# A change to a kernel

A Trainium2 kernel in Tile for eight cores. Each change is traced through the code before it is run; then its result is given, and at the end why.

## The inputs

From the reference program:

~~~python
D_MODEL = 1024
BATCH = 1
SEQ = 1024
DEPTH = 1
ATTN_HEADS = 8
ATTN_HEAD_DIM = 64
ATTN_V_DIM = 2 * ATTN_HEAD_DIM
ATTN_WIDTH = ATTN_HEADS * 2 * ATTN_HEAD_DIM
Q_BLOCK = 128
CONV_WIDTH = 512
CONV_K = 3
POOL_WINDOWS = (2, 4, 8, 16)
POOL_GROUP = 128
POOL_WIDTH = POOL_GROUP * len(POOL_WINDOWS)
N_BRANCH = 3
D_FF = -(-8 * D_MODEL // (3 * 256)) * 256
EPS = 1e-6
OFF_Q = 0
OFF_K = OFF_Q + ATTN_WIDTH
OFF_V = OFF_K + ATTN_WIDTH
OFF_CB = OFF_V + ATTN_WIDTH
OFF_CC = OFF_CB + CONV_WIDTH
OFF_CH = OFF_CC + CONV_WIDTH
OFF_POOL = OFF_CH + CONV_WIDTH
OFF_GATE = OFF_POOL + POOL_WIDTH
IN_COLS = OFF_GATE + N_BRANCH * D_MODEL
kernel_name = "hybrid_diffattn_conv_pool_gated"
_drawn_inputs = setup_float32
def setup_float32(seed: int = 0) -> dict:
    key = jax.random.key(0)
    ks = jax.random.split(key, 24)
    f32 = jnp.float32
    nrm = lambda k, shape, fan_in: jax.random.normal(k, shape, f32) * fan_in ** -0.5
    gain = lambda k, shape: 1.0 + 0.02 * jax.random.normal(k, shape, f32)
    L, D = DEPTH, D_MODEL
    return {
        "x": jax.random.normal(ks[0], (BATCH, SEQ, D), f32),
        "g_pre_mix": gain(ks[1], (L, D)),
        "w_in": nrm(ks[2], (L, D, IN_COLS), D),
        "b_gate": 0.02 * jax.random.normal(ks[3], (L, N_BRANCH * D), f32),
        "lambda_q1": 0.1 * jax.random.normal(ks[4], (L, ATTN_HEAD_DIM), f32),
        "lambda_k1": 0.1 * jax.random.normal(ks[5], (L, ATTN_HEAD_DIM), f32),
        "lambda_q2": 0.1 * jax.random.normal(ks[6], (L, ATTN_HEAD_DIM), f32),
        "lambda_k2": 0.1 * jax.random.normal(ks[7], (L, ATTN_HEAD_DIM), f32),
        "subln_g": gain(ks[8], (L, ATTN_V_DIM)),
        "w_attn_proj": nrm(ks[9], (L, ATTN_WIDTH, D), ATTN_WIDTH),
        "conv_w": nrm(ks[10], (L, CONV_K, CONV_WIDTH), CONV_K),
        "w_conv_proj": nrm(ks[11], (L, CONV_WIDTH, D), CONV_WIDTH),
        "pool_w": nrm(ks[12], (L, len(POOL_WINDOWS), POOL_GROUP, POOL_GROUP), POOL_GROUP),
        "pool_scale": 1.0 + 0.1 * jax.random.normal(ks[13], (L, POOL_WIDTH), f32),
        "w_pool_proj": nrm(ks[14], (L, POOL_WIDTH, D), POOL_WIDTH),
        "w_out": nrm(ks[15], (L, D, D), D),
        "g_post_mix": gain(ks[16], (L, D)),
        "g_pre_ffn": gain(ks[17], (L, D)),
        "w_gate_up": nrm(ks[18], (L, D, 2 * D_FF), D),
        "w_down": nrm(ks[19], (L, D_FF, D), D_FF),
        "g_post_ffn": gain(ks[20], (L, D)),
    }
def setup_float32(seed=0):
    import zlib
    import numpy as np
    out = dict(_drawn_inputs(seed))
    spreads = {}
    factors = {'b_gate': 8.0,
     'lambda_k1': 4.161,
     'lambda_q2': 4.429,
     'subln_g': 6.254,
     'g_post_mix': 3.472,
     'g_pre_ffn': 3.462,
     'g_post_ffn': 18.538,
     'pool_scale': 2.692}
    for name, (base, spread) in spreads.items():
        noise = np.random.default_rng([zlib.crc32(name.encode()), seed]).standard_normal(out[name].shape)
        drawn = base * np.exp(spread * noise) if base else spread * noise
        out[name] = __import__('jax').numpy.asarray(drawn.astype(out[name].dtype))
    for name, factor in factors.items():
        out[name] = (out[name] * factor).astype(out[name].dtype)
    return out
def setup_inputs():
    return {k: jnp.asarray(v).astype(jnp.bfloat16) for k, v in setup_float32(0).items()}
~~~

## The kernel

This version passes the check below.

~~~python
import numpy as np
from concourse import mybir
import concourse.bass as bass
from concourse.libnrt import PhysicalAddress, get_dma_mask_from_physical, logical_to_physical_core_id
BF = mybir.dt.bfloat16
F32 = mybir.dt.float32
AF = mybir.ActivationFunctionType
ALU = mybir.AluOpType
AX = mybir.AxisListType
ET = mybir.EngineType
G8 = [list(range(8))]
EPS = 1e-6
NEG = -30000.0
OFF_Q, OFF_K, OFF_V = 0, 1024, 2048
OFF_CB, OFF_CC, OFF_CH, OFF_POOL, OFF_GATE = 3072, 3584, 4096, 4608, 5120
DFF = 2816
KB = 1024
PIECES = ((0, 384), (384, 256), (640, 256), (896, 128))
def input_shard_spec():
    return {}
def _bands():
    bf = mybir.dt.np(BF)
    t = np.zeros((8, 128, 8, 128), np.float64)
    a = np.arange(128)
    dist = a[None, :] - a[:, None]
    for r in range(8):
        w = 2 ** (r // 2 + 1)
        t[r, :, 0] = dist == 1
        t[r, :, 1] = dist == 2
        t[r, :, 2] = dist + 128 == 1
        t[r, :, 3] = dist + 128 == 2
        t[r, :, 4] = ((dist >= 0) & (dist < w)) / w - (dist == 0)
        t[r, :, 5] = (dist + 128 < w) / w
        first = ((dist >= 0) & (dist < w)) / np.minimum(a + 1, w)[None, :] - (dist == 0)
        t[r, :, 6] = first.astype(bf).astype(np.float64)
        t[r, :, 7] = first - t[r, :, 6]
    return t.astype(bf)
def kernel(tc, ins, outs):
    nc = tc.nc
    out = outs[0]
    sync, act, dve, pool, pe = nc.sync, nc.scalar, nc.vector, nc.gpsimd, nc.tensor
    btab = nc.inline_tensor(_bands(), name="band_table")
    w_in = ins["w_in"][0]
    x_in = ins["x"][0]
    pid = sync.partition_id()
    with (
        tc.sbuf_pool(name="big", bufs=1) as big,
        tc.sbuf_pool(name="mix", bufs=1) as mix,
        tc.sbuf_pool(name="con", bufs=1) as con,
        tc.sbuf_pool(name="tmp", bufs=2) as tmp,
        tc.psum_pool(name="ps", bufs=1) as psp,
        tc.manual_schedule(),
    ):
        def bt(shape, dt, name, off):
            return big.tile(shape, dt, name=name, offset=off)
        def mt(shape, dt, name, off, **kw):
            return mix.tile(shape, dt, name=name, offset=off, **kw)
        def ps1(shape=(128, 512), dt=F32):
            return psp.tile(list(shape), dt, name="b1", tag="b1", bufs=4)
        def pso(dt=F32):
            return ps1((128, 128), dt)[:]
        def ps2():
            return psp.tile([128, 1024], F32, name="b2", tag="b2", bufs=2)
        xsh = [bt([128, 4, 1024], BF, f"xs{h}", 8 * h * KB) for h in range(2)]
        xs = lambda i: xsh[i // 4][:, i % 4, :]
        xT = bt([128, 8, 1024], BF, "xT", 16 * KB)
        wi = bt([128, 8, 1024], BF, "wi", 32 * KB)
        wap = bt([128, 8, 1024], BF, "wap", 48 * KB)
        wcp = bt([128, 4, 1024], BF, "wcp", 64 * KB)
        wpp = bt([128, 4, 1024], BF, "wpp", 72 * KB)
        wo = bt([128, 8, 1024], BF, "wo", 80 * KB)
        guf = [bt([128, 8, 2, 512], BF, f"gu{b}", (96 + 16 * b) * KB) for b in range(3)]
        T = 144
        def ld_x(i):
            sync.dma_start(out=xs(i), in_=x_in[i * 128:(i + 1) * 128, :])
        def ld_w(dst0, n, src0, mul):
            sync.dma_start(
                out=wi[:, :, dst0:dst0 + n],
                in_=w_in[:, bass.ds(pid * mul + src0, n)].rearrange("(k p) n -> p k n", p=128),
            )
        quad = con.tile([128, 128], F32, name="quad")
        rows = con.tile([32, 128], BF, name="rows")
        R_GPRE, R_GFFN, R_PSC, R_BG, R_SUB, R_LAM = 0, 8, 16, 20, 23, 24
        pool.memset(rows[:], 0.0)
        ident = con.tile([128, 128], BF, name="ident")
        maskn = con.tile([128, 128], BF, name="maskn")
        pool.memset(ident[:], 0.0)
        pool.affine_select(out=ident[:], in_=ident[:], compare_op=ALU.not_equal, fill=1.0,
                           base=0, pattern=[[-1, 128]], channel_multiplier=1)
        ones = con.tile([128, 128], F32, name="ones")
        pool.memset(ones[:], 1.0)
        pool.memset(maskn[:], 0.0)
        pool.affine_select(out=maskn[:], in_=maskn[:], compare_op=ALU.is_ge, fill=NEG,
                           base=0, pattern=[[-1, 128]], channel_multiplier=1)
        mhalf = con.tile([128, 1], F32, name="mhalf")
        pool.memset(mhalf[:], -0.5)
        epst = con.tile([128, 1], F32, name="epst")
        pool.memset(epst[:], EPS)
        pool.memset(quad[:], 0.0)
        for k in range(-3, 4):
            pool.affine_select(out=quad[:], in_=quad[:], compare_op=ALU.not_equal, fill=1.0,
                               base=32 * k, pattern=[[-1, 128]], channel_multiplier=1)
        def row(r, src, n=1, w=128):
            sync.dma_start(out=rows[r:r + n, 0:w], in_=src)
        vec = lambda nm: ins[nm][0].rearrange("(c p) -> c p", p=128)
        ld_x(0)
        row(R_GPRE, vec("g_pre_mix"), 8)
        for i in range(1, 4):
            ld_x(i)
        ld_w(0, 128, OFF_Q, 128)
        ld_w(128, 128, OFF_K, 128)
        row(R_SUB, ins["subln_g"][0:1, :])
        row(R_BG, ins["b_gate"][0][bass.ds(pid * 384, 384)].rearrange("(c p) -> c p", p=128), 3)
        ld_w(256, 128, OFF_V, 128)
        row(R_LAM, ins["lambda_q1"][0:1, :], 1, 64)
        row(R_LAM + 1, ins["lambda_k1"][0:1, :], 1, 64)
        ld_x(4)
        row(R_LAM + 2, ins["lambda_q2"][0:1, :], 1, 64)
        row(R_LAM + 3, ins["lambda_k2"][0:1, :], 1, 64)
        ld_x(5)
        row(R_PSC, vec("pool_scale"), 4)
        row(R_GFFN, vec("g_pre_ffn"), 8)
        ld_x(6)
        ld_x(7)
        ld_w(384, 64, OFF_CB, 64)
        ld_w(448, 64, OFF_POOL, 64)
        ld_w(512, 64, OFF_CC, 64)
        ld_w(576, 64, OFF_CH, 64)
        cwb = con.tile([128, 3, 64], BF, name="cwb")
        sync.dma_start(out=cwb[:], in_=ins["conv_w"][0:1, :, bass.ds(pid * 64, 64)].to_broadcast([128, 3, 64]))
        ld_w(640, 384, OFF_GATE, 384)
        bands = mt([128, 8, 128], BF, "bands", 23 * KB)
        sync.dma_start(out=bands[:], in_=btab[bass.ds(pid, 1), :, :, :].rearrange("o p a b -> (o p) a b"))
        xown = con.tile([128, 1024], BF, name="xown")
        gpm = con.tile([128, 1024], BF, name="gpm")
        gpf = con.tile([128, 256], BF, name="gpf")
        poolw = mt([128, 4, 128], BF, "poolw", 25 * KB)
        sync.dma_start(out=xown[:], in_=x_in[bass.ds(pid * 128, 128), :])
        sync.dma_start(out=poolw[:], in_=ins["pool_w"][0].rearrange("g c d -> c g d"))
        sync.dma_start(out=wcp[:], in_=ins["w_conv_proj"][0].rearrange("(k p) n -> p k n", p=128))
        sync.dma_start(out=wpp[:], in_=ins["w_pool_proj"][0].rearrange("(k p) n -> p k n", p=128))
        for nm_, t_ in (("w_attn_proj", wap), ("w_out", wo)):
            for hf_ in range(2):
                sync.dma_start(out=t_[:, hf_ * 4:(hf_ + 1) * 4, :],
                               in_=ins[nm_][0][hf_ * 512:(hf_ + 1) * 512, :].rearrange("(k p) n -> p k n", p=128))
        sync.dma_start(out=gpm[:], in_=ins["g_post_mix"][0:1, :].to_broadcast([128, 1024]))
        for q in range(4):
            sync.dma_start(out=gpf[q * 32:(q + 1) * 32, :], in_=ins["g_post_ffn"][0:1, q * 256:(q + 1) * 256].to_broadcast([32, 256]))
        wgu = ins["w_gate_up"][0]
        def ld_gu(t, b):
            n = min(512, DFF - b * 512)
            for u in range(2):
                sync.dma_start(out=t[:, :, u, :n],
                               in_=wgu[:, u * DFF + b * 512:u * DFF + b * 512 + n].rearrange("(k p) n -> p k n", p=128))
        for b in range(3):
            ld_gu(guf[b], b)
        def rstd_of(dst, ss):
            pool.tensor_scalar(out=dst, in0=ss, scalar1=EPS, scalar2=None, op0=ALU.add)
            pool.tensor_tensor(out=dst, in0=dst, in1=mhalf[:].to_broadcast(list(dst.shape)), op=ALU.pow)
        cols = con.tile([128, 32], F32, name="cols")
        gpre = cols[:, R_GPRE:R_GPRE + 8]
        gffn = cols[:, R_GFFN:R_GFFN + 8]
        psc = cols[:, R_PSC:R_PSC + 4]
        bgh = con.tile([128, 3], F32, name="bgh")
        subs = con.tile([128, 1], F32, name="subs")
        nlam = con.tile([128, 1], F32, name="nlam")
        gprec = con.tile([128, 8], F32, name="gprec")
        def warm(cnt, one=False):
            p = ps1() if one else ps2()
            for n in range(cnt):
                pe.matmul(p[:, 0:128], ident[:], maskn[:], start=True, stop=True)
        def small_g():
            p = psp.tile([128, 2048], BF, name="b2", tag="b2", bufs=2)
            pe.transpose(p[:, 0:8], rows[0:8, :], ident[0:8, 0:8])
            dve.tensor_copy(out=gprec[:], in_=p[:, 0:8])
        lp = con.tile([64, 2], F32, name="lp")
        def small_rest():
            p = ps1((128, 32), BF)
            pe.transpose(p[:], rows[:], ident[0:32, 0:32])
            dve.tensor_copy(out=cols[:], in_=p[:])
            for j in range(2):
                pool.tensor_tensor(out=lp[:, j:j + 1], in0=cols[0:64, R_LAM + 2 * j:R_LAM + 2 * j + 1],
                                   in1=cols[0:64, R_LAM + 2 * j + 1:R_LAM + 2 * j + 2], op=ALU.mult)
        def small_lam():
            p = ps1((128, 2))
            pe.matmul(p[:], ones[0:64, :], lp[:], start=True, stop=True)
            lexp = con.tile([128, 2], F32, name="lexp")
            act.activation(out=lexp[:], in_=p[:], func=AF.Exp)
            dve.scalar_tensor_tensor(out=nlam[:], in0=lexp[:, 1:2], scalar=-0.2, in1=lexp[:, 0:1], op0=ALU.add, op1=ALU.subtract)
            dve.tensor_scalar(out=subs[:], in0=cols[:, R_SUB:R_SUB + 1], scalar1=0.8, scalar2=None, op0=ALU.mult)
            dve.tensor_scalar(out=bgh[:], in0=cols[:, R_BG:R_BG + 3], scalar1=0.5, scalar2=None, op0=ALU.mult)
        xss = con.tile([128, 8], F32, name="xss")
        xr = con.tile([128, 8], F32, name="xr")
        Rb = bt([128, 512], F32, "Rb", 4 * KB)
        dg = bt([128, 4, 128], F32, "dg", 6 * KB)
        def junk_of(eng, w=1024):
            n = "ja" if eng is act else "jd"
            return tmp.tile([128, 1024], BF, name=n, tag=n, bufs=1)[:, :w]
        def sq(i, eng):
            junk = junk_of(eng)
            if eng is act:
                act.activation(out=junk, in_=xs(i), func=AF.Square, scale=1.0 / 32, accum_out=xss[:, i:i + 1])
            else:
                dve.scalar_tensor_tensor(out=junk, in0=xs(i), scalar=1.0 / 1024, in1=xs(i),
                                         op0=ALU.mult, op1=ALU.mult, accum_out=xss[:, i:i + 1])
        def rs4(h):
            s = slice(4 * h, 4 * h + 4)
            rstd_of(xr[:, s], xss[:, s])
        def xfirst():
            pts = [ps1((128, 1024), BF) for _ in range(4)]
            for i in range(4):
                for c in range(8):
                    pe.transpose(pts[c // 2][:, (c % 2) * 512 + i * 128:(c % 2) * 512 + (i + 1) * 128], xs(i)[:, c * 128:(c + 1) * 128], ident[:])
                sq(i, dve if i % 2 else act)
            rs4(0)
            for c in (0, 4, 1, 5, 2, 6, 3, 7):
                src = pts[c // 2][:, (c % 2) * 512:(c % 2) * 512 + 512]
                if c < 4:
                    dve.tensor_scalar(out=xT[:, c, 0:512], in0=src, scalar1=gprec[:, c:c + 1], scalar2=None, op0=ALU.mult)
                else:
                    act.activation(out=xT[:, c, 0:512], in_=src, func=AF.Copy, scale=gprec[:, c:c + 1])
        def rmm():
            for i in range(4):
                dve.tensor_scalar(out=dg[:, i, :], in0=ident[:], scalar1=xr[:, i:i + 1], scalar2=None, op0=ALU.mult)
            p = ps1()
            for i in range(4):
                pe.matmul(p[:, i * 128:(i + 1) * 128], ones[:], dg[:, i, :], start=True, stop=True)
            act.copy(out=Rb[:], in_=p[:])
        def xnorm1():
            rs4(1)
        def xscale1():
            for i in range(4, 8):
                dve.tensor_scalar(out=xs(i), in0=xs(i), scalar1=xr[:, i:i + 1], scalar2=None, op0=ALU.mult)
        def xtrans1(c0, c1):
            for c in range(c0, c1, 2):
                pt = ps1((128, 1024), BF)
                for cc_ in range(2):
                    for j in range(4):
                        pe.transpose(pt[:, (4 * cc_ + j) * 128:(4 * cc_ + j + 1) * 128], xsh[1][:, j, (c + cc_) * 128:(c + cc_ + 1) * 128], ident[:])
                for cc_ in range(2):
                    d = xT[:, c + cc_, 512:1024]
                    sr = pt[:, cc_ * 512:(cc_ + 1) * 512]
                    if c % 4 == 0:
                        dve.tensor_scalar(out=d, in0=sr, scalar1=gprec[:, c + cc_:c + cc_ + 1], scalar2=None, op0=ALU.mult)
                    else:
                        act.activation(out=d, in_=sr, func=AF.Copy, scale=gprec[:, c + cc_:c + cc_ + 1])
        qT = bt([128, 1024], BF, "qT", (T + 0) * KB)
        kT = bt([128, 1024], BF, "kT", (T + 2) * KB)
        V = bt([128, 8, 128], BF, "V", (T + 4) * KB)
        def proj_T(col, h):
            p = ps1()
            for n, k in enumerate((0, 4, 1, 5, 2, 6, 3, 7)):
                pe.matmul(p[:], wi[:, k, col:col + 128], xT[:, k, h * 512:(h + 1) * 512], start=(n == 0), stop=(n == 7))
            return p
        def qk(h, col, dst):
            p = proj_T(col, h)
            d = dst[:, h * 512:(h + 1) * 512]
            if h == 0:
                return lambda: dve.scalar_tensor_tensor(out=d, in0=p[:], scalar=1.0 if col else 0.125, in1=Rb[:], op0=ALU.mult, op1=ALU.mult)
            if col:
                dve.tensor_copy(out=d, in_=p[:])
            else:
                act.activation(out=d, in_=p[:], func=AF.Copy, scale=0.125)
        def v_(h):
            p = ps1()
            for j in range(4):
                s = 4 * h + j
                for k in range(8):
                    pe.matmul(p[:, j * 128:(j + 1) * 128], xT[:, k, s * 128:(s + 1) * 128], wi[:, k, 256:384],
                              start=(k == 0), stop=(k == 7))
            if h:
                act.copy(out=V[:, 4:8, :], in_=p[:].rearrange("p (a b) -> p a b", a=4))
            else:
                for j in range(4):
                    act.activation(out=V[:, j, :], in_=p[:, j * 128:(j + 1) * 128], func=AF.Copy, scale=xr[:, j:j + 1])
        GP = bt([128, 8, 128], BF, "GP", 0)
        Uc = bt([128, 8, 64], F32, "Uc", 2 * KB)
        UW = bt([128, 3, 8, 64], BF, "UW", 8 * KB)
        cps = bt([128, 8, 128], BF, "cps", 11 * KB)
        def cp(h, b):
            p = ps1()
            for j in range(2):
                s = 4 * h + 2 * b + j
                for k in range(8):
                    pe.matmul(p[:, j * 256:(j + 1) * 256], xT[:, k, s * 128:(s + 1) * 128], wi[:, k, 384:640],
                              start=(k == 0), stop=(k == 7))
            hc = tmp.tile([128, 2, 64], F32, name="hc")
            s0 = 4 * h + 2 * b
            pv = p[:].rearrange("p (a b) -> p a b", a=2)
            if h:
                act.copy(out=GP[:, s0:s0 + 2, :], in_=pv[:, :, 0:128])
                act.copy(out=hc[:], in_=pv[:, :, 192:256])
                dve.tensor_tensor(out=Uc[:, s0:s0 + 2, :], in0=pv[:, :, 128:192], in1=hc[:], op=ALU.mult)
            else:
                for j in range(2):
                    r = xr[:, s0 + j:s0 + j + 1]
                    act.activation(out=GP[:, s0 + j, :], in_=pv[:, j, 0:128], func=AF.Copy, scale=r)
                    act.activation(out=hc[:, j, :], in_=pv[:, j, 192:256], func=AF.Copy, scale=r)
                for j in range(2):
                    r = xr[:, s0 + j:s0 + j + 1]
                    dve.scalar_tensor_tensor(out=Uc[:, s0 + j, :], in0=pv[:, j, 128:192], scalar=r, in1=hc[:, j, :],
                                             op0=ALU.mult, op1=ALU.mult)
        def taps():
            for j in range(3):
                pool.tensor_tensor(out=UW[:, j], in0=Uc[:], in1=cwb[:, j:j + 1, :].to_broadcast([128, 8, 64]), op=ALU.mult)
        def convpool():
            f = lambda t: t.rearrange("p a b -> p (a b)")
            p = ps1()
            pe.matmul(p[:], ident[:], f(UW[:, 2]), start=True, stop=False)
            pe.matmul(p[:], bands[:, 0, :], f(UW[:, 1]), start=False, stop=False)
            pe.matmul(p[:], bands[:, 1, :], f(UW[:, 0]), start=False, stop=False)
            pe.matmul(p[:, 64:], bands[:, 2, :], f(UW[:, 1, 0:7]), start=False, stop=False)
            pe.matmul(p[:, 64:], bands[:, 3, :], f(UW[:, 0, 0:7]), start=False, stop=True)
            dve.tensor_tensor(out=cps[:, :, 0:64], in0=p[:].rearrange("p (a b) -> p a b", a=8), in1=GP[:, :, 0:64], op=ALU.mult)
            p = ps1()
            pe.matmul(p[:, 0:64], bands[:, 6, :], GP[:, 0, 64:128], start=True, stop=False)
            pe.matmul(p[:, 0:64], bands[:, 7, :], GP[:, 0, 64:128], start=False, stop=True)
            p3 = p[:].rearrange("p (a b) -> p a b", a=8)
            pe.matmul(p3[:, 1:8, :], bands[:, 4, :], GP[:, 1:8, 64:128], start=True, stop=False)
            pe.matmul(p3[:, 1:8, :], bands[:, 5, :], GP[:, 0:7, 64:128], start=False, stop=True)
            act.copy(out=cps[:, :, 64:128], in_=p3)
        ats = bt([128, 8, 128], BF, "ats", (T + 14) * KB)
        atr = mt([128, 8, 128], BF, "atr", 13 * KB)
        cpr = mt([128, 2, 512], BF, "cpr", 15 * KB)
        gts = mt([128, 3, 8, 128], BF, "gts", 0)
        gtr = mt([128, 24, 128], BF, "gtr", 17 * KB)
        def gate(h, g):
            p = proj_T(640 + g * 128, h)
            t = tmp.tile([128, 512], F32, name="gt", tag="f32s", bufs=2)
            if h == 0:
                dve.tensor_tensor(out=t[:], in0=p[:], in1=Rb[:], op=ALU.mult)
            act.activation(out=t[:], in_=p[:] if h else t[:], func=AF.Tanh, scale=0.5, bias=bgh[:, g:g + 1])
            fins.append(lambda: dve.tensor_scalar(out=gts[:, g, 4 * h:4 * h + 4, :].rearrange("p a b -> p (a b)"), in0=t[:],
                                                  scalar1=0.5, scalar2=0.5, op0=ALU.mult, op1=ALU.add))
        fins = []
        def fin():
            for f in fins:
                f()
            fins.clear()
        st_ = {}
        def S(i):
            W = (i + 1) * 128
            if i < 4:
                s = ps2()
                sc = [s[:, 0:W], s[:, 512:512 + W]]
            else:
                sc = [ps2()[:, 0:W] for _ in range(2)]
            for c in range(2):
                for n0 in range(0, W, 512):
                    n = min(512, W - n0)
                    pe.matmul(sc[c][:, n0:n0 + n], qT[c * 64:(c + 1) * 64, i * 128:W], kT[c * 64:(c + 1) * 64, n0:n0 + n],
                              start=True, stop=(n0 + n < W))
            for c in range(2):
                pe.matmul(sc[c][:, i * 128:W], ident[:], maskn[:], start=False, stop=True)
            nm = tmp.tile([128, 2], F32, name="nm")
            ll = tmp.tile([128, 2], F32, name="ll")
            if i < 4:
                dve.tensor_reduce(out=nm[:], in_=s[:].rearrange("p (c w) -> p c w", c=2)[:, :, 0:W], axis=AX.X, op=ALU.max, negate=True)
            Ps = []
            for c in range(2):
                if i >= 4:
                    dve.tensor_reduce(out=nm[:, c:c + 1], in_=sc[c], axis=AX.X, op=ALU.max, negate=True)
                P = big.tile([128, 1024], BF, name=f"P{c}", tag=f"P{c}", offset=(T + 6 + 4 * c) * KB, bufs=2)
                act.activation(out=P[:, :W], in_=sc[c], func=AF.Exp, bias=nm[:, c:c + 1], accum_out=ll[:, c:c + 1])
                Ps.append(P)
            st_[i] = (Ps, ll)
        def DD(i):
            Ps, ll = st_[i]
            W = (i + 1) * 128
            rr = tmp.tile([128, 1], F32, name="rr")
            dve.reciprocal(out=rr[:], in_=ll[:, 1:2])
            cf = tmp.tile([128, 1], F32, name="cf")
            dve.tensor_scalar(out=cf[:], in0=ll[:, 0:1], scalar1=rr[:], scalar2=nlam[:], op0=ALU.mult, op1=ALU.mult)
            dve.scalar_tensor_tensor(out=Ps[0][:, :W], in0=Ps[1][:, :W], scalar=cf[:], in1=Ps[0][:, :W], op0=ALU.mult, op1=ALU.add)
            le = tmp.tile([128, 1], F32, name="le", tag="le", bufs=4)
            pool.tensor_scalar(out=le[:], in0=ll[:, 0:1], scalar1=ll[:, 0:1], scalar2=EPS, op0=ALU.mult, op1=ALU.mult)
            st_[i] = (Ps[0], le)
        def PT(i):
            Pd, le = st_[i]
            PTt = mix.tile([128, 8, 128], BF, name="PT", tag="PT", offset=6 * KB, bufs=2)
            st_[i] = (PTt, le)
            p = ps1((128, 1024), BF)
            for j in range(i + 1):
                pe.transpose(p[:, j * 128:(j + 1) * 128], Pd[:, j * 128:(j + 1) * 128], ident[:])
            d = PTt[:].rearrange("p a b -> p (a b)")
            W = (i + 1) * 128
            if i in (2, 4, 5):
                act.copy(out=d[:, :W], in_=p[:, :W])
            else:
                dve.tensor_copy(out=d[:, :W], in_=p[:, :W])
        def PV(i):
            PTt, le = st_[i]
            o = pso()
            for j in range(i + 1):
                pe.matmul(o, PTt[:, j, :], V[:, j, :], start=(j == 0), stop=(j == i))
            oj = tmp.tile([128, 128], F32, name="oj")
            oc = tmp.tile([128, 128], F32, name="oc")
            dve.tensor_copy(out=oc[:], in_=o)
            os_ = tmp.tile([128, 1], F32, name="os")
            orr = tmp.tile([128, 1], F32, name="orr")
            act.activation(out=oj[:], in_=oc[:], func=AF.Square, scale=float(128 ** -0.5), accum_out=os_[:])
            pool.tensor_tensor(out=orr[:], in0=os_[:], in1=le[:], op=ALU.add)
            pool.tensor_tensor(out=orr[:], in0=orr[:], in1=mhalf[:], op=ALU.pow)
            st_[i] = (oc[:], orr)
        def yn(i):
            o, orr = st_[i]
            y = tmp.tile([128, 128], BF, name="y")
            dve.tensor_scalar(out=y[:], in0=o, scalar1=orr[:], scalar2=None, op0=ALU.mult)
            st_[i] = y
        def Y(i):
            yt = pso(BF)
            pe.transpose(yt, st_[i][:], ident[:])
            act.activation(out=ats[:, i, :], in_=yt, func=AF.Copy, scale=subs[:])
        st = con.tile([128, 16], F32, name="st")
        cc2 = mt([128, 4, 128], BF, "cc2", 10 * KB)
        pp2 = mt([128, 4, 128], BF, "pp2", 11 * KB)
        pq = mt([128, 4, 128], BF, "pq", 12 * KB)
        v3 = lambda t: t.rearrange("p (a b) -> p a b", b=128)
        m1 = mt([128, 1024], F32, "m1", 23 * KB)
        m2 = mt([128, 1024], F32, "m2", 0)
        mT = mt([128, 8, 128], BF, "mT", 4 * KB)
        def projD(wt, yt, nk, use, two=False, hs=(0, 1)):
            for h in hs:
                p = ps2()[:, 0:512] if two else ps1()
                for d in range(4):
                    for k in range(nk):
                        pe.matmul(p[:, d * 128:(d + 1) * 128], wt[:, k, (4 * h + d) * 128:(4 * h + d + 1) * 128], yt[:, k, :],
                                  start=(k == 0), stop=(k == nk - 1))
                use(h, p)
        def cptrans():
            for dst, lo in ((pp2, 64), (cc2, 0)):
                p = ps1((128, 512), BF)
                for j in range(4):
                    pe.transpose(p[:, j * 128:(j + 1) * 128], cpr[:, lo // 64, j * 128:(j + 1) * 128], ident[:])
                if lo:
                    act.copy(out=dst[:].rearrange("p a b -> p (a b)"), in_=p[:])
                else:
                    dve.tensor_copy(out=dst[:].rearrange("p a b -> p (a b)"), in_=p[:])
            p = ps1()
            for g in range(4):
                pe.matmul(p[:, g * 128:(g + 1) * 128], poolw[:, g, :], pp2[:, g, :], start=True, stop=True)
            dve.tensor_tensor(out=pq[:], in0=v3(p[:]), in1=psc.rearrange("p (a o) -> p a o", o=1).to_broadcast([128, 4, 128]), op=ALU.mult)
        def cproj(h):
            def use(h, p):
                dve.tensor_tensor(out=v3(m1[:])[:, 4 * h:4 * h + 4], in0=v3(p[:]), in1=gtr[:, 8 + 4 * h:12 + 4 * h, :], op=ALU.mult)
            projD(wcp, cc2, 4, use, hs=(h,))
        def pproj(h):
            def use(h, p):
                sl = slice(512 * h, 512 * h + 512)
                dve.tensor_tensor(out=v3(m2[:])[:, 4 * h:4 * h + 4], in0=v3(p[:]), in1=gtr[:, 16 + 4 * h:20 + 4 * h, :], op=ALU.mult)
                pool.tensor_tensor(out=m1[:, sl], in0=m1[:, sl], in1=m2[:, sl], op=ALU.add)
            projD(wpp, pq, 4, use, hs=(h,))
        with tc.collective(replica_groups=G8, shared_outs=[cpr[:], atr[:], gtr[:]], sems=3) as cc:
            warm(18)
            small_g()
            xfirst()
            fq = qk(0, 0, qT)
            rmm()
            sq(4, dve)
            sq(5, dve)
            fq()
            sq(6, act)
            qk(0, 128, kT)()
            sq(7, act)
            small_rest()
            v_(0)
            xnorm1()
            small_lam()
            S(0); xscale1(); S(1); DD(0)
            cp(0, 0); PT(0); xtrans1(0, 4); DD(1); cp(0, 1); PV(0)
            S(2); yn(0); xtrans1(4, 8); PT(1); DD(2); qk(1, 0, qT); Y(0); PV(1)
            act.activation(out=junk_of(act), in_=xown[:], func=AF.Square, scale=1.0 / 32, accum_out=st[:, 0:1])
            S(3); yn(1); qk(1, 128, kT); PT(2); DD(3); v_(1); Y(1); PV(2)
            S(7); yn(2); cp(1, 0); PT(3); cp(1, 1); taps(); DD(7); Y(2); PV(3)
            S(6); yn(3); gate(0, 0); PT(7); DD(6); fin(); convpool(); Y(3); PV(7)
            inc = cc.remote_dma_broadcast_einops(cpr[:].rearrange("p t (r c) -> p t r c", r=8), cps[:].rearrange("p s (t c) -> p s t c", t=2),
                                                 remote_sem=cc.sems[0], rearrange="R p S t c -> S p t R c")
            cc.wait_inc(cc.sems[0], inc, acquire=[cpr[:]])
            S(5); yn(7); gate(0, 1); PT(6); DD(5); gate(0, 2); Y(7); PV(6)
            S(4); yn(6); fin(); gate(1, 0); PT(5); DD(4); gate(1, 1); Y(6); PV(5)
            yn(5); fin(); PT(4); gate(1, 2); PV(4); Y(5); fin(); cptrans()
            inc = cc.remote_dma_broadcast_einops(gtr[:].rearrange("p (r g) c -> p r g c", g=3), gts[:], remote_sem=cc.sems[2], rearrange="R p g S c -> S p R g c")
            cc.wait_inc(cc.sems[2], inc, acquire=[gtr[:]])
            yn(4); Y(4)
            gul = [bt([128, 8, 2, 512 if b < 2 else 256], BF, f"gu{3 + b}", 16 * b * KB) for b in range(3)]
            act.copy(out=gul[0][0:1, 0, 0, 0:1], in_=ats[0:1, 4, 0:1])
            inc = cc.remote_dma_broadcast_einops(atr[:], ats[:], remote_sem=cc.sems[1], rearrange="R p S c -> S p R c")
            cc.wait_inc(cc.sems[1], inc, acquire=[atr[:]])
            cproj(0)
            cproj(1)
            pproj(0)
            pproj(1)
        for b in range(3):
            ld_gu(gul[b], 3 + b)
        gus = guf + gul
        wd = [bt([128, 4, 1024], BF, f"wd{k}", (48 + 8 * k) * KB) for k in (2, 3, 0, 1)]
        wd.append(bt([128, 4, 1024], BF, "wd4", 80 * KB))
        wd.append(bt([128, 2, 1024], BF, "wd5", 88 * KB))
        for k in range(6):
            n = 4 if k < 5 else 2
            sync.dma_start(out=wd[k][:], in_=ins["w_down"][0][k * 512:k * 512 + n * 128, :].rearrange("(k p) n -> p k n", p=128))
        def use(h, p):
            for q in range(2):
                g = slice(4 * h + 2 * q, 4 * h + 2 * q + 2)
                dve.tensor_tensor(out=v3(m2[:])[:, g], in0=v3(p)[:, 2 * q:2 * q + 2], in1=gtr[:, g, :], op=ALU.mult)
            for q in range(2):
                s = slice(512 * h + 256 * q, 512 * h + 256 * q + 256)
                g = slice(4 * h + 2 * q, 4 * h + 2 * q + 2)
                dve.tensor_tensor(out=mT[:, g, :].rearrange("p a b -> p (a b)"), in0=m1[:, s], in1=m2[:, s], op=ALU.add)
        projD(wap, atr, 8, use, True, hs=(0,))
        projD(wap, atr, 8, use, True, hs=(1,))
        mg = mt([128, 1024], BF, "mg", 10 * KB)
        hT = mt([128, 8, 128], BF, "hT", 8 * KB)
        sx = con.tile([128, 3, 4], F32, name="sx")
        sm = con.tile([128, 4], F32, name="sm")
        D1 = mt([128, 128], BF, "D1", 6 * KB)
        dr = mt([128, 128], F32, "dr", 6 * KB + 512)
        R2 = mt([128, 128], F32, "R2", 7 * KB)
        hTn = mt([128, 8, 128], BF, "hTn", 13 * KB)
        NP = len(PIECES)
        wops = [None] * NP
        def wout(n, k0=0, k1=8):
            lo, w = PIECES[n]
            if k0 == 0:
                wops[n] = ps1()
            for k in range(k0, k1):
                pe.matmul(wops[n][:, :w], mT[:, k, :], wo[:, k, lo:lo + w], start=(k == 0), stop=(k == 7))
        def wsq(n):
            lo, w = PIECES[n]
            act.activation(out=junk_of(act, w), in_=wops[n][:, :w], func=AF.Square, scale=1.0 / 32, accum_out=sx[:, 0, n:n + 1])
        def wmg(n):
            lo, w = PIECES[n]
            dve.tensor_tensor(out=mg[:, lo:lo + w], in0=wops[n][:, :w], in1=gpm[:, lo:lo + w], op=ALU.mult)
        def wxg(n):
            lo, w = PIECES[n]
            s = slice(lo, lo + w)
            dve.scalar_tensor_tensor(out=junk_of(dve, w), in0=mg[:, s], scalar=2.0 / 1024, in1=xown[:, s], op0=ALU.mult, op1=ALU.mult,
                                     accum_out=sx[:, 2, n:n + 1])
        def wsm(n):
            lo, w = PIECES[n]
            act.activation(out=junk_of(act, w), in_=mg[:, lo:lo + w], func=AF.Square, scale=1.0 / 32, accum_out=sx[:, 1, n:n + 1])
        pool.tensor_scalar(out=st[:, 0:1], in0=st[:, 0:1], scalar1=EPS, scalar2=None, op0=ALU.add)
        wout(0, 0, 4)
        wout(1, 0, 4)
        wout(0, 4, 8)
        wsq(0); wmg(0); wxg(0)
        wout(1, 4, 8)
        wsq(1); wmg(1); wsm(0); wxg(1)
        wout(2)
        wsq(2); wmg(2); wsm(1); wxg(2)
        dve.tensor_reduce(out=sm[:, 0:1], in_=sx[:, 0, 0:3], axis=AX.X, op=ALU.add)
        dve.tensor_scalar(out=sm[:, 0:1], in0=sm[:, 0:1], scalar1=EPS, scalar2=None, op0=ALU.add)
        wout(3)
        hps = [psp.tile([128, 1024], F32, name="b2", tag="b2", bufs=2) for _ in range(2)]
        hp = lambda c: hps[c // 4][:, (c % 4) // 2 * 512 + (c % 2) * 128:(c % 4) // 2 * 512 + (c % 2) * 128 + 128]
        for c in range(8):
            pe.matmul(hp(c), xown[:, c * 128:(c + 1) * 128], ident[:], start=(c % 2 == 0), stop=False)
        wsq(3)
        pool.tensor_tensor(out=st[:, 1:2], in0=sm[:, 0:1], in1=sx[:, 0, 3:4], op=ALU.add)
        pool.tensor_tensor(out=st[:, 2:3], in0=st[:, 1:2], in1=mhalf[:], op=ALU.pow)
        r1 = st[:, 2:3]
        wmg(3)
        wsm(2)
        wxg(3)
        warm(8, True)
        dve.tensor_scalar(out=D1[:], in0=ident[:], scalar1=r1, scalar2=None, op0=ALU.mult)
        for c in range(8):
            pe.matmul(hp(c), mg[:, c * 128:(c + 1) * 128], D1[:], start=False, stop=(c % 2 == 1))
        wsm(3)
        for c in range(0, 8, 2):
            pt = hps[c // 4][:, (c % 4) // 2 * 512:(c % 4) // 2 * 512 + 256]
            if c % 4:
                for j in range(2):
                    act.activation(out=hT[:, c + j, :], in_=pt[:, j * 128:(j + 1) * 128], func=AF.Copy, scale=gffn[:, c + j:c + j + 1])
            else:
                dve.tensor_tensor(out=hT[:, c:c + 2, :], in0=v3(pt), op=ALU.mult,
                                  in1=gffn[:, c:c + 2].rearrange("p (a o) -> p a o", o=1).to_broadcast([128, 2, 128]))
        dve.reciprocal(out=st[:, 3:4], in_=st[:, 1:2])
        dve.tensor_reduce(out=sm[:, 1:3], in_=sx[:, 1:3, :], axis=AX.X, op=ALU.add)
        dve.tensor_scalar(out=st[:, 5:6], in0=sm[:, 1:2], scalar1=st[:, 3:4], scalar2=st[:, 0:1], op0=ALU.mult, op1=ALU.add)
        dve.tensor_scalar(out=st[:, 6:7], in0=sm[:, 2:3], scalar1=r1, scalar2=st[:, 5:6], op0=ALU.mult, op1=ALU.add)
        pool.tensor_tensor(out=st[:, 4:5], in0=st[:, 6:7], in1=mhalf[:], op=ALU.pow)
        r2 = st[:, 4:5]
        dve.tensor_scalar(out=dr[:], in0=ident[:], scalar1=r2, scalar2=None, op0=ALU.mult)
        xm4 = mt([128, 4, 256], F32, "xm4", 23 * KB)
        def resid(n):
            g, q = n // 4, n % 4
            gs, qs = slice(g * 32, (g + 1) * 32), slice(q * 256, (q + 1) * 256)
            dve.scalar_tensor_tensor(out=xm4[q * 32:(q + 1) * 32, g, :], in0=mg[gs, qs], scalar=r1[gs], in1=xown[gs, qs], op0=ALU.mult, op1=ALU.add)
        hf = mt([128, 22, 128], BF, "hf", 17 * KB)
        for b in range(6):
            nb = 4 if b < 5 else 2
            pgu = []
            rh = hTn if b else hT
            for u in range(2):
                if b == 0 and u:
                    p = ps1()
                    pe.matmul(p[:, 0:128], ones[:], dr[:], start=True, stop=True)
                    act.copy(out=R2[:], in_=p[:, 0:128])
                    dve.tensor_tensor(out=hTn[:], in0=hT[:], in1=R2[:].rearrange("p (o b) -> p o b", o=1).to_broadcast([128, 8, 128]), op=ALU.mult)
                p = ps2() if u else ps1()
                for j in range(nb):
                    for k in range(8):
                        pe.matmul(p[:, j * 128:(j + 1) * 128], gus[b][:, k, u, j * 128:(j + 1) * 128], rh[:, k, :],
                                  start=(k == 0), stop=(k == 7))
                pgu.append(p)
            n = nb * 128
            t = tmp.tile([128, 512], F32, name="ft", tag="f32s", bufs=2)
            gin = pgu[0][:, :n]
            if b == 0:
                rb4 = R2[:].rearrange("p (o b) -> p o b", o=1).to_broadcast([128, 4, 128])
                gin = mt([128, 512], F32, "g0", 0)[:]
                dve.tensor_tensor(out=v3(gin), in0=v3(pgu[0][:, :n]), in1=rb4, op=ALU.mult)
            act.activation(out=t[:, :n], in_=gin, func=AF.Tanh, scale=0.5)
            t2 = tmp.tile([128, 512], F32, name="ft2", tag="f32s", bufs=2)
            dve.scalar_tensor_tensor(out=t2[:, :n], in0=t[:, :n], scalar=1.0, in1=gin, op0=ALU.add, op1=ALU.mult)
            if b == 0:
                dve.tensor_tensor(out=v3(t2[:]), in0=v3(t2[:]), in1=rb4, op=ALU.mult)
            dve.scalar_tensor_tensor(out=hf[:, 4 * b:4 * b + nb, :].rearrange("p a b -> p (a b)"), in0=t2[:, :n], scalar=0.5,
                                     in1=pgu[1][:, :n], op0=ALU.mult, op1=ALU.mult)
            for r in range(3 * b, min(16, 3 * b + 3)):
                resid(r)
        fg = mt([128, 4, 256], F32, "fg", 0)
        ob = mt([128, 4, 256], BF, "ob", 4 * KB)
        ss = con.tile([128, 8], F32, name="ss")
        oall = [bt([128, 8, 256], BF, f"oall{g}", (96 + 4 * g) * KB) for g in range(4)]
        oview = out[0].rearrange("(r g s) (q c) -> g q s r c", r=8, g=4, q=4)
        def norm_a(g):
            sg = ps2()
            pe.matmul(sg[:, 0:1], quad[:], ss[:, g:g + 1], start=True, stop=True)
            act.activation(out=ss[:, 4 + g:5 + g], in_=sg[:, 0:1], func=AF.Sqrt, bias=epst[:])
            dve.reciprocal(out=ss[:, 4 + g:5 + g], in_=ss[:, 4 + g:5 + g])
            dve.scalar_tensor_tensor(out=ob[:, g, :], in0=fg[:, g, :], scalar=ss[:, 4 + g:5 + g], in1=xm4[:, g, :], op0=ALU.mult, op1=ALU.add)
        def send(cc, g):
            for arm in tc.SwitchCoreId([ET.Pool, ET.SP], n=128):
                first = arm.logical - arm.logical % 8
                phys = [logical_to_physical_core_id(first + r, 0, trn_type="TRN2") for r in range(8)]
                masks = [get_dma_mask_from_physical(p, phys[0]) for p in phys]
                rank = arm.logical % 8
                root = PhysicalAddress.from_phys(phys[0])
                cc.remote_dma(oall[g][:, rank, :], ob[:, g, :], remote_sem=cc.sems[g],
                              pid=root.pnc, routing_id=root.rid, dma_engine_mask=masks[rank])
                if rank == 0:
                    cc.wait_inc(cc.sems[g], sum(bin(m).count("1") for m in masks), acquire=[oall[g][:]])
                    for q in range(4):
                        sync.dma_start(out=oview[g, q], in_=oall[g][q * 32:(q + 1) * 32, :, :])
        with tc.collective(replica_groups=G8, shared_outs=[o[:] for o in oall], sems=4) as cc:
            for g in range(4):
                p = ps1()
                for f in range(22):
                    for q in range(4):
                        pe.matmul(p[q * 32:(q + 1) * 32, 0:256], hf[:, f, g * 32:(g + 1) * 32], wd[f // 4][:, f % 4, q * 256:(q + 1) * 256],
                                  start=(f == 0), stop=(f == 21))
                    if g and f == 7:
                        norm_a(g - 1)
                        send(cc, g - 1)
                act.activation(out=junk_of(act, 256), in_=p[:, 0:256], func=AF.Square, scale=1.0 / 32, accum_out=ss[:, g:g + 1])
                dve.tensor_tensor(out=fg[:, g, :], in0=p[:, 0:256], in1=gpf[:], op=ALU.mult)
            norm_a(3)
            send(cc, 3)
~~~

## The check

Each version is built for the chip and then run in the instruction-level simulator with its race detector on. The run must end, and the outputs must be finite and agree with the reference within bounds. A version can fail by a data race, a semaphore race, a deadlock, NaN or inf, wrong values, a read of memory that it has not written, or a refusal by the build. The simulator fills memory that was never written with NaN and refuses most reads of bytes that still belong to an earlier tile. Tile gives a tile its slot at its first write; tiles of one tag take their slots in the order in which the code first writes them, while other ready work may be reordered; a deadlock over slots is found when the kernel is built.

## Change 1, to the kernel above

~~~diff
--- before.py
+++ after.py
@@ -114,6 +114,7 @@
         ld_w(256, 128, OFF_V, 128)
         row(R_LAM, ins["lambda_q1"][0:1, :], 1, 64)
         row(R_LAM + 1, ins["lambda_k1"][0:1, :], 1, 64)
+        ld_w(640, 384, OFF_GATE, 384)
         ld_x(4)
         row(R_LAM + 2, ins["lambda_q2"][0:1, :], 1, 64)
         row(R_LAM + 3, ins["lambda_k2"][0:1, :], 1, 64)
@@ -128,7 +129,6 @@
         ld_w(576, 64, OFF_CH, 64)
         cwb = con.tile([128, 3, 64], BF, name="cwb")
         sync.dma_start(out=cwb[:], in_=ins["conv_w"][0:1, :, bass.ds(pid * 64, 64)].to_broadcast([128, 3, 64]))
-        ld_w(640, 384, OFF_GATE, 384)
         bands = mt([128, 8, 128], BF, "bands", 23 * KB)
         sync.dma_start(out=bands[:], in_=btab[bass.ds(pid, 1), :, :, :].rearrange("o p a b -> (o p) a b"))
         xown = con.tile([128, 1024], BF, name="xown")
@@ -152,8 +152,7 @@
             for u in range(2):
                 sync.dma_start(out=t[:, :, u, :n],
                                in_=wgu[:, u * DFF + b * 512:u * DFF + b * 512 + n].rearrange("(k p) n -> p k n", p=128))
-        for b in range(3):
-            ld_gu(guf[b], b)
+        ld_gu(guf[0], 0)
         def rstd_of(dst, ss):
             pool.tensor_scalar(out=dst, in0=ss, scalar1=EPS, scalar2=None, op0=ALU.add)
             pool.tensor_tensor(out=dst, in0=dst, in1=mhalf[:].to_broadcast(list(dst.shape)), op=ALU.pow)
@@ -440,10 +439,13 @@
             for g in range(4):
                 pe.matmul(p[:, g * 128:(g + 1) * 128], poolw[:, g, :], pp2[:, g, :], start=True, stop=True)
             dve.tensor_tensor(out=pq[:], in0=v3(p[:]), in1=psc.rearrange("p (a o) -> p a o", o=1).to_broadcast([128, 4, 128]), op=ALU.mult)
-        def cproj(h):
+        def cproj(h, two=False):
             def use(h, p):
-                dve.tensor_tensor(out=v3(m1[:])[:, 4 * h:4 * h + 4], in0=v3(p[:]), in1=gtr[:, 8 + 4 * h:12 + 4 * h, :], op=ALU.mult)
-            projD(wcp, cc2, 4, use, hs=(h,))
+                late = lambda: dve.tensor_tensor(out=v3(m1[:])[:, 4 * h:4 * h + 4], in0=v3(p[:]), in1=gtr[:, 8 + 4 * h:12 + 4 * h, :], op=ALU.mult)
+                lates.append(late) if two else late()
+            lates = []
+            projD(wcp, cc2, 4, use, two, hs=(h,))
+            return lates[0] if two else None
         def pproj(h):
             def use(h, p):
                 sl = slice(512 * h, 512 * h + 512)
@@ -464,29 +466,31 @@
             sq(7, act)
             small_rest()
             v_(0)
-            xnorm1()
-            small_lam()
-            S(0); xscale1(); S(1); DD(0)
-            cp(0, 0); PT(0); xtrans1(0, 4); DD(1); cp(0, 1); PV(0)
-            S(2); yn(0); xtrans1(4, 8); PT(1); DD(2); qk(1, 0, qT); Y(0); PV(1)
+            S(0); S(1); small_lam(); xnorm1()
+            gate(0, 0); DD(0); gate(0, 1); PT(0); DD(1); fin(); xscale1(); gate(0, 2); PV(0); PT(1); fin()
+            xtrans1(0, 4); yn(0); S(2); cp(0, 0); PV(1); Y(0); DD(2)
+            xtrans1(4, 8); yn(1); cp(0, 1); PT(2); Y(1); S(3); qk(1, 0, qT); PV(2)
             act.activation(out=junk_of(act), in_=xown[:], func=AF.Square, scale=1.0 / 32, accum_out=st[:, 0:1])
-            S(3); yn(1); qk(1, 128, kT); PT(2); DD(3); v_(1); Y(1); PV(2)
-            S(7); yn(2); cp(1, 0); PT(3); cp(1, 1); taps(); DD(7); Y(2); PV(3)
-            S(6); yn(3); gate(0, 0); PT(7); DD(6); fin(); convpool(); Y(3); PV(7)
+            DD(3); yn(2); qk(1, 128, kT); PT(3); Y(2)
+            S(7); v_(1); PV(3); cp(1, 0); yn(3); DD(7); cp(1, 1); taps(); Y(3); PT(7)
+            S(6); convpool()
             inc = cc.remote_dma_broadcast_einops(cpr[:].rearrange("p t (r c) -> p t r c", r=8), cps[:].rearrange("p s (t c) -> p s t c", t=2),
                                                  remote_sem=cc.sems[0], rearrange="R p S t c -> S p t R c")
             cc.wait_inc(cc.sems[0], inc, acquire=[cpr[:]])
-            S(5); yn(7); gate(0, 1); PT(6); DD(5); gate(0, 2); Y(7); PV(6)
-            S(4); yn(6); fin(); gate(1, 0); PT(5); DD(4); gate(1, 1); Y(6); PV(5)
-            yn(5); fin(); PT(4); gate(1, 2); PV(4); Y(5); fin(); cptrans()
+            act.copy(out=guf[1][0:1, 0, 0, 0:1], in_=cps[0:1, 7, 64:65])
+            for b in (1, 2):
+                ld_gu(guf[b], b)
+            PV(7); DD(6); gate(1, 0); yn(7); PT(6); S(5); fin(); Y(7); PV(6); DD(5)
+            gate(1, 1); yn(6); PT(5); S(4); fin(); Y(6); PV(5); DD(4)
+            gate(1, 2); yn(5); cptrans(); PT(4); fin(); Y(5)
             inc = cc.remote_dma_broadcast_einops(gtr[:].rearrange("p (r g) c -> p r g c", g=3), gts[:], remote_sem=cc.sems[2], rearrange="R p g S c -> S p R g c")
             cc.wait_inc(cc.sems[2], inc, acquire=[gtr[:]])
-            yn(4); Y(4)
+            PV(4); yn(4); cproj_mm = cproj(0, True); Y(4)
             gul = [bt([128, 8, 2, 512 if b < 2 else 256], BF, f"gu{3 + b}", 16 * b * KB) for b in range(3)]
             act.copy(out=gul[0][0:1, 0, 0, 0:1], in_=ats[0:1, 4, 0:1])
             inc = cc.remote_dma_broadcast_einops(atr[:], ats[:], remote_sem=cc.sems[1], rearrange="R p S c -> S p R c")
             cc.wait_inc(cc.sems[1], inc, acquire=[atr[:]])
-            cproj(0)
+            cproj_mm()
             cproj(1)
             pproj(0)
             pproj(1)
~~~

### Trace

1. Hunks in order.
 a. `ld_w(640, 384, OFF_GATE, 384)` moves earlier in the sync queue: `wi` columns 640..1023.
 b. Its old call goes.
 c. Only `ld_gu(guf[0], 0)` stays up front; `guf[1]` and `guf[2]` load later.
 d. `cproj` gains `two`: the product goes to a `b2` tile, and the DVE write of `m1` is returned as a closure.
 e. The attention, gate, conv and pool order is rewritten. It touches tags `b1` (4), `b2` (2), `P0/P1` (2), `PT` (2), `f32s` (2), `ll/nm/oc/orr/y` (2) and `le` (4), plus `gts`, `GP`, `Uc`, `UW`, `cps`.
 f. A one-element `act.copy` into `guf[1]` precedes its loads inside the collective.
 g. `cproj(0, True)` is issued before the `atr` send; `cproj_mm()` runs after the wait.

2. Hunks a and b. `wi` is one tile written in disjoint column ranges: 0..383, 384..639, 640..1023. The moved load keeps range and source. Its readers are `proj_T(640 + g * 128, h)`, all later. Closed.

3. Who writes what the early gates read? `gate(0, 0)` reads `wi`, `xT[:, k, 0:512]`, `Rb` and `bgh`. `xT`'s first half comes from `xfirst()`, `Rb` from `rmm()`, and `bgh` from `small_lam()`, now after `S(1)` but still before the gate. `DD(0)` needs `nlam`, also from `small_lam()`, which follows `small_rest()` and its `lp`. `S(0)` and `S(1)` need only `qT`, `kT` columns 0..255, written by `fq()` and the `kT` closure. `xscale1()` follows `xnorm1()`, which follows `sq(4)`..`sq(7)`. Closed.

4. Second-half data. `xtrans1(0, 4)` and `(4, 8)` follow `xscale1()`. `qk(1, 0, qT)`, `qk(1, 128, kT)`, `v_(1)`, `cp(1, *)` and `gate(1, *)` all follow `xtrans1(4, 8)`. `S(7)` follows both `qk(1, ...)` calls. `PV(3)` reads V blocks 0..3 from `v_(0)`; `PV(7)` comes after `v_(1)`. Closed.

5. Is every head-row stage run once and in order? Row 0: S, DD, PT, PV, yn, Y, with `Y(0)` after `yn(0)`. Row 3: `S(3)` ends in line three, then `DD(3)`, `PT(3)`, `PV(3)`, `yn(3)`, `Y(3)`. Row 7: `S(7)`, `DD(7)`, `PT(7)`, `PV(7)`, `yn(7)`, `Y(7)`. Row 4: `S(4)`, `DD(4)`, `PT(4)`, `PV(4)`, `yn(4)`, `Y(4)`. Rows 1, 2, 6, 5 follow the same sequence. All eight `ats` blocks are written before the `atr` send. `st_[i]` never holds the wrong kind of entry.

6. Slot cycles over `P0/P1`. First writes run 0, 1, 2, 3, 7, 6, 5, 4, and S number n needs the PT of number n-2. `S(2)` after `PT(0)`: yes. `S(3)` after `PT(1)`: yes. `S(7)` after `PT(2)`: yes. `S(6)` after `PT(3)`: yes. `S(5)` after `PT(7)`: `PT(7)` ends the preceding line. `S(4)` after `PT(6)`: yes. No write waits on a later reader.

7. `PT`, two slots: `PT(2)` needs `PV(0)`, `PT(3)` needs `PV(1)`, `PT(7)` needs `PV(2)`, `PT(6)` needs `PV(3)`, `PT(5)` needs `PV(7)`, `PT(4)` needs `PV(6)`. The tightest is `PT(5)`, in the line after `PV(7)`. Closed.

8. The small tags. `ll` is freed by DD: `S(7)` needs `DD(2)`, `S(6)` needs `DD(3)`, `S(5)` needs `DD(7)`, `S(4)` needs `DD(6)`; all precede. `oc/orr` are freed by yn: `PV(2)` after `yn(0)`, `PV(3)` after `yn(1)`, `PV(7)` after `yn(2)`, `PV(6)` after `yn(3)`, `PV(5)` after `yn(7)`, `PV(4)` after `yn(6)`. `y` is freed by Y: `yn(2)` after `Y(0)`, `yn(3)` after `Y(1)`, `yn(7)` after `Y(2)`, `yn(6)` after `Y(3)`, `yn(5)` after `Y(7)`, `yn(4)` after `Y(6)`. `le` with four: `DD(7)` needs `PV(0)` and `DD(4)` needs `PV(3)`. Every edge points backward.

9. `f32s` holds two `t` tiles until `fin()`. `gate(0, 0)` and `gate(0, 1)` fill both, `fin()` drains them, `gate(0, 2)` takes the next and the second `fin()` drains it. Each `gate(1, g)` is followed by its own `fin()`; the last precedes the `gtr` send, so all six parts of `gts` are written. Closed.

10. PSUM. `b1` users evacuate their tile in the same call, apart from the unchanged `fq` closure. Does the held `b2` tile of `cproj(0, True)` starve another? After it come `Y(4)`, `cproj(1)` and `pproj`, all `b1`; the next `b2` users are `projD(wap, ...)`, after `cproj_mm()`. One slot is held and one is free; the last S, `S(4)`, was drained by its Exp earlier. Its four groups of 128 columns run one after another in one bank, each finished before the next starts, which meets the Trainium skill's PSUM page on `first_mm` clearing a bank's bits: the data of finished groups stays. Closed.

11. The `cproj` closure. `p` is the access pattern `ps2()[:, 0:512]`; `p[:]` re-slices an access pattern, and `r1[gs]` shows single-slice indexing of one. `lates` is bound before `projD` calls `use`, and `h` is the parameter. The operation writes `m1` from one PSUM input and `gtr`, in fp32, so the operands are legal for DVE. It runs after `cc.wait_inc(cc.sems[2], ...)`. `cc2` is complete, since `cptrans()` comes earlier. `m1` covers 23..27 KiB, over `bands` and `poolw`, whose last readers are `convpool()` and `cptrans()`. Closed.

12. Overlaid SBUF. `Rb` at 4..6 KiB stays live through the early gates; `GP` 0..2 and `Uc` 2..4 do not touch it. `UW` 8..11 and `cps` 11..13 lie over `xsh[1]` (8..16), last read by `xtrans1(4, 8)`, before `taps()` and `convpool()`. `gts` at 0..6 KiB of `mix` meets only `m2` and `mT`, written later, while `PT` has 6..10. `taps()` follows all four `cp` calls. Closed.

13. The `guf[1]` copy. `act.copy(out=guf[1][0:1, 0, 0, 0:1], in_=cps[0:1, 7, 64:65])` is one element to one element. `convpool()` writes `cps[:, :, 64:128]`, so the source exists. `ld_gu(guf[1], 1)` then overwrites the byte pair; both accesses are on the same tile and Tile orders the write after write. `guf[2]` is first written by its DMA. Both are read in the feed-forward loop, well after. Is a cross-core cycle possible if the wait blocks a queue holding later work? The send of `cps` precedes the wait on each core; `PV(7)` now follows the wait, but no send of `cps` depends on `PV(7)`. Closed.

14. Collective order stays `sems[0]`, `sems[2]`, `sems[1]`, with the same counts and `acquire` lists. `cptrans()` still follows the `cpr` wait, and the `gul[0]` copy still precedes the `atr` send. No semaphore gains a second waiter. How Tile handles a local DMA inside the first collective is not printed, though the second collective also issues `sync.dma_start` inside its block.

15. Weighing: no fault was found. The riskiest new access is the `b2` tile held across the `atr` wait, closed by `cproj_mm()` standing before `projD(wap, atr, 8, use, True, ...)`; next is the two-slot chain `PT(5)` after `PV(7)`. The forecast is a pass.

Verdict before the run: it passes the check (chance of passing: 88 in 100).

### Result

The version passed the check.

## Why change 1 passed

A near version deadlocked:

~~~text
concourse.bass_interp.DeadlockException: Deadlock detected!
Tile gt_489 (needed by I-490, InstTensorTensor from kernel.py::330) is waiting for a slot of tag 'f32s' of pool 'tmp' (bufs=2); all of that tag's slots are held by gt_443, gt_462.
Tile b1_521 (needed by I-522, InstMatmult from kernel.py::238) is waiting for a slot of tag 'b1' (without tag= or offset=, a tile's tag is its name) of pool 'ps' (bufs=4); all of that tag's slots are held by b1_480, b1_492, b1_503, b1_510.
If the tiles on a line above must be live at the same time, raise bufs= for their tag or give some of them another tag.
[cut]
~~~

From that version to this one:

~~~diff
--- before.py
+++ after.py
@@ -468,5 +468,5 @@
             v_(0)
             S(0); S(1); small_lam(); xnorm1()
-            gate(0, 0); DD(0); gate(0, 1); PT(0); DD(1); xscale1(); gate(0, 2); PV(0); PT(1); fin()
+            gate(0, 0); DD(0); gate(0, 1); PT(0); DD(1); fin(); xscale1(); gate(0, 2); PV(0); PT(1); fin()
             xtrans1(0, 4); yn(0); S(2); cp(0, 0); PV(1); Y(0); DD(2)
             xtrans1(4, 8); yn(1); cp(0, 1); PT(2); Y(1); S(3); qk(1, 0, qT); PV(2)
~~~

The near version broke at tag `f32s` of pool `tmp`, with `bufs=2`. Each `gate` takes one `t` from it, and `t`'s last reader is the closure that `gate` appends to `fins`. That reader is not issued until `fin()` runs, so at most two gates may stand between two `fin()` calls where the third would first write its `t` on the reader's engine, as `gate(0, g)` does.

The change puts three gates close together: `gate(0, 0); DD(0); gate(0, 1); PT(0); DD(1); fin(); xscale1(); gate(0, 2)`. The `fin()` before `xscale1()` issues the two DVE reads that free both slots before the third `t` is first written.

The near version differs only by lacking that `fin()`. Its message says gt_489 waits for a slot of `f32s` held by gt_443 and gt_462, which matches the third gate's `dve.tensor_tensor(out=t[:], ...)`: the two reads that would free those slots are issued behind it on the same engine, in the `fin()` after `PT(1)`. The line on `b1_521`, with all four `b1` slots held, is likely a consequence: stalled DVE work stops draining PSUM tiles.

The slot rule comes from the stated check: a tile takes its slot at its first write, in code order. The original kernel also kept to two gates per `fin()`. Later, each `gate(1, g)` has its own `fin()`.

The trace in hindsight. The forecast was right. Step 9 decided it, by counting two `t` tiles before `fin()`; step 15 nevertheless ranked the `b2` tile and `PT(5)` as riskiest.
Step 3, "need only `qT`, `kT`": `S` also reads `ident` and `maskn`.
Step 5, "`S(3)` ends in line three": it stands in the fourth of the rewritten lines, the one that begins `xtrans1(4, 8)`, before `qk(1, 0, qT)` and `PV(2)`.
Step 6, "`PT(7)` ends the preceding line": `S(6); convpool()` and the `cpr` send stand between that line and the one with `S(5)`.
Step 10, "evacuate their tile in the same call, apart from": `wout` tiles are drained by `wsq` and `wmg`.
Step 12, "meets only `m2` and `mT`": `g0`, `fg` and `ob` overlap it too, later.
Step 14's open doubt, local DMAs inside the first collective, is settled for this check. On a chip: not run.

To carry over. When reordering calls whose tile is freed only by a deferred closure, count the tiles first written between two flushes against that tag's `bufs`.
